# A change to a kernel

A Trainium2 kernel in raw Bass. Each change is traced through the code before it is run; then its result is given, and at the end why.

## The inputs

From the reference program:

~~~python
D_MODEL = 1024
BATCH = 1
SEQ = 512
DEPTH = 1
DEC_BATCH = 1
DEC_SEQ = 32
PAST_LEN = 1024
CHUNK = 64
EPS = 1e-6
H_A = 8
Q_LORA = 384
KV_LORA = 256
NOPE = 64
ROPE = 32
V_A = 64
ROPE_THETA = 10000.0
Q_BLOCK = 128
MLA_SCALE = (NOPE + ROPE) ** -0.5
H_B = 8
DH_B = 64
BAND_PREV = 8
BAND = (BAND_PREV + 1) * CHUNK
WINDOW_B = BAND_PREV * CHUNK
REL_CLIP = 256
BAND_SCALE = DH_B ** -0.5
PEER_HEADS = 8
N_KEYS = 128
N_EXPERTS = N_KEYS * N_KEYS
D_KEY = 256
TOPK = 16
PEER_BLOCK = 128
PLE_DIM = 256
IN_SPLITS = (Q_LORA, KV_LORA, ROPE, H_B * DH_B, H_B * DH_B, H_B * DH_B, D_MODEL, D_MODEL)
IN_COLS = sum(IN_SPLITS)
kernel_name = "hybrid_mla_band_peer_stream_step"
_drawn_inputs = setup_inputs
def setup_inputs(seed: int = 0) -> dict:
    key = jax.random.key(seed)
    ks = iter(jax.random.split(key, 40))
    nrm = lambda shape, s=1.0: jax.random.normal(next(ks), shape, jnp.float32) * s
    gain = lambda shape: 1.0 + nrm(shape, 0.05)
    wb = min(WINDOW_B, PAST_LEN)
    return {
        "x_prompt": nrm((BATCH, SEQ, D_MODEL)),
        "x_sample": nrm((DEC_BATCH, DEC_SEQ, D_MODEL)),
        "cache_latent": nrm((DEPTH, DEC_BATCH, PAST_LEN, KV_LORA)),
        "cache_krope": nrm((DEPTH, DEC_BATCH, PAST_LEN, ROPE)),
        "cache_band_k": nrm((DEPTH, DEC_BATCH, wb, H_B, DH_B)),
        "cache_band_v": nrm((DEPTH, DEC_BATCH, wb, H_B, DH_B)),
        "p_prompt": nrm((DEPTH, BATCH, SEQ, PLE_DIM)),
        "p_sample": nrm((DEPTH, DEC_BATCH, DEC_SEQ, PLE_DIM)),
        "g_mix": gain((DEPTH, D_MODEL)),
        "w_in": nrm((DEPTH, D_MODEL, IN_COLS), D_MODEL ** -0.5),
        "g_q_lora": gain((DEPTH, Q_LORA)),
        "g_kv_lora": gain((DEPTH, KV_LORA)),
        "w_uq": nrm((DEPTH, Q_LORA, H_A * (NOPE + ROPE)), Q_LORA ** -0.5),
        "w_uk": nrm((DEPTH, KV_LORA, H_A, NOPE), KV_LORA ** -0.5),
        "w_uv": nrm((DEPTH, KV_LORA, H_A, V_A), KV_LORA ** -0.5),
        "rel_bias": nrm((DEPTH, H_B, 2 * REL_CLIP + 1), 0.1),
        "w_a_proj": nrm((DEPTH, H_A * V_A, D_MODEL), (H_A * V_A) ** -0.5),
        "w_b_proj": nrm((DEPTH, H_B * DH_B, D_MODEL), (H_B * DH_B) ** -0.5),
        "w_out": nrm((DEPTH, D_MODEL, D_MODEL), D_MODEL ** -0.5),
        "g_ffn": gain((DEPTH, D_MODEL)),
        "w_query": nrm((DEPTH, D_MODEL, PEER_HEADS * D_KEY), D_MODEL ** -0.5),
        "sub_keys": nrm((DEPTH, PEER_HEADS, 2, N_KEYS, D_KEY // 2), (D_KEY // 2) ** -0.5),
        "expert_u": nrm((DEPTH, N_EXPERTS, D_MODEL), D_MODEL ** -0.5),
        "expert_v": nrm((DEPTH, N_EXPERTS, D_MODEL), 0.5),
        "g_ple": gain((DEPTH, D_MODEL)),
        "w_ple_gate": nrm((DEPTH, D_MODEL, D_MODEL), D_MODEL ** -0.5),
        "w_ple_proj": nrm((DEPTH, PLE_DIM, D_MODEL), PLE_DIM ** -0.5),
        "g_final": gain((D_MODEL,)),
    }
def setup_inputs(seed=0):
    import zlib
    import numpy as np
    out = dict(_drawn_inputs(seed))
    spreads = {}
    factors = {'g_q_lora': 4.268, 'rel_bias': 3.13, 'g_ple': 6.317}
    for name, (base, spread) in spreads.items():
        noise = np.random.default_rng([zlib.crc32(name.encode()), seed]).standard_normal(out[name].shape)
        drawn = base * np.exp(spread * noise) if base else spread * noise
        out[name] = __import__('jax').numpy.asarray(drawn.astype(out[name].dtype))
    for name, factor in factors.items():
        out[name] = (out[name] * factor).astype(out[name].dtype)
    return out
~~~

## The kernel

This version passes the check below. Parts that the changes do not touch are left out, as marked.

~~~python
from contextlib import ExitStack
import numpy as np
# ... lines 3 to 8 stand in the diff
AXX = mybir.AxisListType.X
AXXY = mybir.AxisListType.XY
P = 128
D = 1024
KD = D // P
SEQ, SAMP, PAST = 512, 32, 1024
T = SEQ + SAMP
H2 = T // 2
# ... lines 17 to 24 left out
MLA3 = MLAK // 3
NEG = -1e30
REMOVED = -3e38
EPS = 1e-6
QT = SEQ // P
TT = QT + 1
# ... lines 31 to 38 stand in the diff
G_MIX, G_FFN, G_PLE, G_FIN, G_Q, G_KV, G_END = 0, 8, 16, 24, 32, 35, 37
def tensor_wait(nc, k, pe, sem, value):
    pe.wait_ge(sem, value)
    nc.tensor.matmul(k.ps[:, 7, 511:512], k.const[:, C_ONES:C_ONES + P], k.const[:, C_ONES:C_ONES + 1],
                     start=True, stop=True)
def rows_of(tile):
    return P if tile < QT else SAMP
class Core:
    pass
def named_semaphores(nc, ctx, prefix, names):
    return [ctx.enter_context(nc.semaphore(f"{prefix}_{n}")) for n in names.split()]
def rms_norm(nc, k, name, sems, use, base, src, dst, chunks, gain, store=None, stores=0):
    squared, summed, rooted, inverted, normed, stored = sems
    with nc.Block(name) as block:
        @block.scalar
        def _(act):
            for c in range(chunks):
                if c >= 2:
                    act.wait_ge(summed, base + c - 1)
                nc.scalar.activation(k.square[:, c % 2, :], src(c), ACT.Square).then_inc(squared, 1)
            act.wait_ge(summed, base + chunks)
            nc.scalar.activation(k.rstd[:, :].rearrange("p (h t) -> p h t", h=2), k.ps[:, 0:2, 0:H2], ACT.Sqrt,
                                 bias=k.const[:, C_EPS:C_EPS + 1], scale=1.0 / (chunks * P)).then_inc(rooted, 1)
        @block.tensor
        def _(pe):
            for c in range(chunks):
                pe.wait_ge(squared, base + c + 1)
                for h in range(2):
                    last = nc.tensor.matmul(k.ps[:, h, 0:H2], k.const[:, C_ONES:C_ONES + P],
                                            k.square[:, c % 2, h * H2:(h + 1) * H2],
                                            start=c == 0, stop=c == chunks - 1)
                last.then_inc(summed, 1)
        @block.vector
        def _(dve):
            dve.wait_ge(rooted, use + 1)
            nc.vector.reciprocal(k.rstd[:, :], k.rstd[:, :]).then_inc(inverted, 1)
            dve.wait_ge(inverted, use + 1)
            for c in range(chunks):
                nc.vector.scalar_tensor_tensor(out=dst(c), in0=src(c), scalar=k.gain[:, gain + c:gain + c + 1],
                                               in1=k.rstd[:, :], op0=ALU.mult, op1=ALU.mult).then_inc(normed, 1)
        if store is not None:
            @block.sync
            def _(sp):
                sp.wait_ge(normed, base + chunks)
                for out, tile in store:
                    sp.dma_start(out, tile).then_inc(stored, 16)
                sp.wait_ge(stored, 16 * (stores + len(store)))
def accumulate(nc, out, pairs):
    n = len(pairs)
    for j, (lhs, rhs) in enumerate(pairs):
        last = nc.tensor.matmul(out, lhs, rhs, start=j == 0, stop=j == n - 1)
    return last
def load_inputs(nc, k, d):
    with nc.Block("load") as block, nc.semaphore("load_done") as loaded:
        @block.sync
        def _(sp):
            sp.dma_start(k.xT[:, :, :], d["xT"]).then_inc(loaded, 16)
            sp.dma_start(k.const[:, :], d["consts"]).then_inc(loaded, 16)
            sp.dma_start(k.gain[:, :], d["gains"]).then_inc(loaded, 16)
            sp.wait_ge(loaded, 48)
def latent_projection(nc, k, d, a):
    blocks = NQ + NC + 1
    with ExitStack() as ctx:
        w = ctx.enter_context(nc.sbuf_tensor("w_small", [P, 2, KD, P], F32))
        w0_in, w1_in, product, bank_free = named_semaphores(nc, ctx, "lp", "w0_in w1_in product bank_free")
        w_in = [w0_in, w1_in]
        with nc.Block("latent_projection") as block:
            @block.sync
            def _(sp):
                for s in range(2):
                    sp.dma_start(w[:, s], d["w_small"][s]).then_inc(w_in[s], 16)
                with sp.Fori(0, blocks // 2 - 1) as i:
                    for s in range(2):
                        sp.wait_ge(product, i * 4 + 2 * s + 2)
                        sp.dma_start(w[:, s], d["w_small"][bass.ds(i * 2 + (s + 2), 1)].rearrange("o p k m -> p (o k) m")
                                     ).then_inc(w_in[s], 16)
            @block.tensor
            def _(pe):
                pe.sem_inc(bank_free, 4)
                with pe.Fori(0, blocks // 2) as i:
                    for s in range(2):
                        pe.wait_ge(w_in[s], i * 16 + 16)
                        for h in range(2):
                            u = 2 * s + h
                            pe.wait_ge(bank_free, i * 4 + u + 1)
                            accumulate(nc, k.ps[:, u, 0:H2],
                                       [(w[:, s, c, :], k.hT[:, c, h * H2:(h + 1) * H2]) for c in range(KD)]
                                       ).then_inc(product, 1)
            @block.scalar
            def _(act):
                with act.Fori(0, blocks // 2) as i:
                    for s in range(2):
                        for h in range(2):
                            u = 2 * s + h
                            act.wait_ge(product, i * 4 + u + 1)
                            nc.scalar.activation(a.proj[:, bass.ds(i * 2 + s, 1), h * H2:(h + 1) * H2],
                                                 k.ps[:, u:u + 1, 0:H2], ACT.Copy).then_inc(bank_free, 1)
def rotary_key(nc, k, d, a):
    with ExitStack() as ctx:
        loaded, turned, summed, copied, flipped, kept, stored = named_semaphores(
            nc, ctx, "rk", "loaded turned summed copied flipped kept stored")
        with nc.Block("rotary_key") as block:
            @block.sync
            def _(sp):
# ... lines 143 to 147 left out
                sp.wait_ge(copied, 2)
                sp.dma_start(d["o_krope"], a.kdup[0:ROPE, :]).then_inc(stored, 16)
                sp.wait_ge(stored, 16)
            @block.vector
            def _(dve):
                dve.wait_ge(loaded, 64)
                nc.vector.tensor_tensor(a.turn[0:NOPE, :], a.proj[0:NOPE, NQ + NC, :], a.rope[0:NOPE, :],
                                        ALU.mult).then_inc(turned, 1)
                for c in range(NC):
                    nc.vector.tensor_copy(a.keyS[:, c, PAST:MLAK], a.proj[:, NQ + c, SEQ:T])
                dve.wait_ge(copied, 2)
                nc.vector.tensor_copy(a.kdupS[NOPE:P, PAST:MLAK], a.kdup[NOPE:P, SEQ:T]).then_inc(kept, 1)
# ... lines 160 to 173 left out
            def _(act):
                for h in range(2):
                    act.wait_ge(summed, h + 1)
                    nc.scalar.activation(a.kdup[:, h * H2:(h + 1) * H2], k.ps[:, h, 0:H2],
                                         ACT.Copy).then_inc(copied, 1)
                for t in range(TT):
# ... lines 180 to 182 left out
                    nc.scalar.activation(out, k.ps[0:r, 2 + t, 0:KVL], ACT.Copy).then_inc(kept, 1)
class Softmax:
    def __init__(self, nc, k, sems, band, sample_keys):
        self.nc, self.k, self.band, self.sample_keys = nc, k, band, sample_keys
        (self.scored, self.biased, self.peaked, self.exped, self.scaled, self.turned, self.probT, self.mixed,
         self.kept, self.inv_done) = sems
    def rows(self, u):
# ... lines 190 to 288 left out
def softmax_buffers(nc, k, ctx, keys, band):
# ... lines 290 to 292 left out
    k.peak, k.rawpeak, k.total, k.inverse = (
        ctx.enter_context(nc.sbuf_tensor(f"{p}_{n}", [P, 2], F32)) for n in ("peak", "rawpeak", "total", "inverse"))
# ... lines 295 to 298 left out
def band_attention(nc, k, d, a):
    with ExitStack() as ctx:
# ... lines 301 to 307 left out
        wq_in, wk_in, wv_in, cache_in, bias_in, projected, in_sbuf, stored, moved = named_semaphores(
# ... lines 309 to 417 left out
            def _(dve):
                with dve.Fori(0, PAIRS) as p:
                    dve.wait_ge(bias_in, p * 32 + 32)
                    sm.vector(dve, p)
def latent_attention(nc, k, d, a):
    with ExitStack() as ctx:
# ... lines 424 to 436 left out
        def load(sp, p):
            sp.dma_start(wq[:, :, :, :].rearrange("p a k m -> p (a k m)"),
                         d["w_uq"][bass.ds(p, 1)].rearrange("o p m -> p (o m)")).then_inc(w_in, 16)
            sp.dma_start(wk[:, :, :].rearrange("p a m -> p (a m)"),
                         d["w_ukT"][bass.ds(p, 1)].rearrange("o p m -> p (o m)")).then_inc(w_in, 16)
            sp.dma_start(wv[:, :, :, :].rearrange("p a k m -> p (a k m)"),
                         d["w_uv"][bass.ds(p, 1)].rearrange("o p m -> p (o m)")).then_inc(w_in, 16)
        with nc.Block("latent_attention") as block:
            @block.sync
            def _(sp):
                load(sp, 0)
                with sp.Fori(0, PAIRS - 1) as p:
                    sp.wait_ge(lowered, p + 1)
                    load(sp, p + 1)
            @block.tensor
            def _(pe):
                with pe.Fori(0, PAIRS) as p:
# ... lines 454 to 460 left out
                    for hh in range(2):
# ... lines 462 to 465 left out
                        for c in range(NC):
                            for h in range(2):
                                bank = (4 + 4 * hh + 2 * c + h) % 8
# ... lines 469 to 495 left out
                    def values(u):
                        r = sm.rows(u)
                        for c in range(NC):
                            pairs = []
# ... lines 500 to 512 left out
            def _(act):
                with act.Fori(0, PAIRS) as p:
# ... lines 515 to 525 left out
                    def keep(u):
                        r, bank = sm.rows(u), 5 + u % 2
# ... lines 528 to 557 left out
def gated_merge(nc, k, d, a):
    KC = 2 * KD + 2 * PAIRS
    with ExitStack() as ctx:
        w = ctx.enter_context(nc.sbuf_tensor("gm_w", [P, 2, KC, P], F32))
        gate = ctx.enter_context(nc.sbuf_tensor("gm_gate", [P, 2, T], F32))
        w0_in, w1_in, gated, valued, gate_done, term, merged = named_semaphores(
            nc, ctx, "gm", "w0_in w1_in gated valued gate_done term merged")
        w_in = [w0_in, w1_in]
        def load(sp, s, m):
            sp.dma_start(w[:, s], d["w_merge"][bass.ds(m, 1)].rearrange("o p k m -> p (o k) m")).then_inc(w_in[s], 16)
        with nc.Block("gated_merge") as block:
            @block.sync
            def _(sp):
                for s in range(2):
                    load(sp, s, s)
                with sp.Fori(0, KD // 2 - 1) as i:
                    for s in range(2):
                        sp.wait_ge(valued, i * 4 + 2 * s + 2)
                        load(sp, s, i * 2 + (s + 2))
# ... lines 577 to 596 left out
            def _(act):
                with act.Fori(0, KD // 2) as i:
                    for s in range(2):
                        act.wait_ge(merged, i * 2 + s)
                        for b in range(2):
                            act.wait_ge(gated, i * 4 + 2 * s + b + 1)
                            nc.scalar.activation(gate[:, b, :].rearrange("p (h t) -> p h t", h=2),
                                                 k.ps[:, 2 * b:2 * b + 2, 0:H2], ACT.Sigmoid).then_inc(gate_done, 1)
# ... lines 605 to 616 left out
def output_projection(nc, k, d, a):
    with ExitStack() as ctx:
        w = ctx.enter_context(nc.sbuf_tensor("op_w", [P, 2, KD, P], F32))
        w0_in, w1_in, product, bank_free = named_semaphores(nc, ctx, "op", "w0_in w1_in product bank_free")
        w_in = [w0_in, w1_in]
        def load(sp, s, m):
            sp.dma_start(w[:, s], d["w_out"][bass.ds(m, 1)].rearrange("o p k m -> p (o k) m")).then_inc(w_in[s], 16)
        with nc.Block("output_projection") as block:
            @block.sync
            def _(sp):
                for s in range(2):
                    load(sp, s, s)
                with sp.Fori(0, KD // 2 - 1) as i:
                    for s in range(2):
                        sp.wait_ge(product, i * 4 + 2 * s + 2)
                        load(sp, s, i * 2 + (s + 2))
# ... lines 633 to 645 left out
            def _(dve):
                with dve.Fori(0, KD // 2) as i:
                    for s in range(2):
                        for h in range(2):
                            u = 2 * s + h
                            dve.wait_ge(product, i * 4 + u + 1)
                            x = k.xT[:, bass.ds(i * 2 + s, 1), h * H2:(h + 1) * H2]
                            nc.vector.tensor_tensor(x, x, k.ps[:, u:u + 1, 0:H2], ALU.add).then_inc(bank_free, 1)
def retrieve(nc, k, d, f):
    with ExitStack() as ctx:
# ... lines 656 to 658 left out
        rest = ctx.enter_context(nc.sbuf_tensor("r_rest", [P, TT, NK], F32))
# ... lines 660 to 678 left out
        def load(sp, s, m):
            sp.dma_start(w[:, s], d["w_query"][bass.ds(m, 1)].rearrange("o p k m -> p (o k) m")).then_inc(w_in[s], 16)
        with nc.Block("retrieve") as block:
            @block.sync
            def _(sp):
                for s in range(2):
                    load(sp, s, s)
                with sp.Fori(0, HEADS - 1) as i:
                    for s in range(2):
                        sp.wait_ge(scored, i * 2 + s + 1)
                        load(sp, s, i * 2 + (s + 2))
            @block.tensor
            def _(pe):
# ... lines 692 to 708 left out
                pe.wait_ge(step, HEADS * STEPS)
                for j in range(3 * TT):
# ... lines 711 to 714 left out
                    nc.tensor.transpose(k.ps[:, j % 4, 0:r], res[0:r, a, t, :],
                                        k.const[0:r, C_IDENT:C_IDENT + r]).then_inc(turned, 1)
            @block.scalar
            def _(act):
                with act.Fori(0, HEADS) as i:
                    for s in range(2):
                        act.wait_ge(queried, i * 2 + s + 1)
                        act.wait_ge(scored, i * 2)
                        nc.scalar.activation(qT[:, s, :].rearrange("p (h t) -> p h t", h=2),
                                             k.ps[:, 2 * s:2 * s + 2, 0:H2], ACT.Copy).then_inc(q_in_sbuf, 1)
                    for s in range(2):
# ... lines 726 to 729 left out
                        nc.scalar.activation(score[0:SAMP, s, QT, :], k.ps[0:SAMP, 5 + 2 * s, 0:P],
                                             ACT.Copy).then_inc(score_in, 1)
                    act.wait_ge(exp_ready, i + 1)
                    nc.scalar.activation(best[:, :, :], best[:, :, :], ACT.Exp).then_inc(exped, 1)
                for j in range(3 * TT):
                    a, t = j // TT, j % TT
                    act.wait_ge(turned, j + 1)
                    nc.scalar.activation(f.pick[:, a, t * P:t * P + rows_of(t)], k.ps[:, j % 4, 0:rows_of(t)],
                                         ACT.Copy).then_inc(turn_free, 1)
            @block.vector
            def _(dve):
                nc.vector.memset(score[:, :, QT, :], 0.0).then_inc(reset, 1)
                dve.wait_ge(reset, 1)
                dve.sem_inc(score_free, 2)
                with dve.Fori(0, HEADS) as i:
                    n, waits = [0], [0]
                    def done(ins):
                        n[0] += 1
                        ins.then_inc(step, 1)
                    def after():
                        vector_wait(step, i * STEPS + n[0])
                    def vector_wait(sem, value):
                        dve.wait_ge(sem, value)
# ... lines 753 to 801 left out
                    nc.vector.tensor_tensor(best[:, :, :], best[:, :, :],
                                            tot[:, :].unsqueeze(2).to_broadcast([P, TT, TOPK]),
                                            ALU.subtract).then_inc(exp_ready, 1)
                    dve.wait_ge(exped, i + 1)
                    done(nc.vector.tensor_reduce(tot[:, :], best[:, :, :], AXX, ALU.add))
                    after()
                    done(nc.vector.reciprocal(tot[:, :], tot[:, :]))
                    after()
                    done(nc.vector.tensor_tensor(res[:, 2, :, bass.ds(i * TOPK, TOPK)], best[:, :, :],
                                                 tot[:, :].unsqueeze(2).to_broadcast([P, TT, TOPK]), ALU.mult))
# ... lines 812 to 948 stand in the diff
        w = ctx.enter_context(nc.sbuf_tensor("le_w", [P, 2, KD + KP, P], F32))
        pT = ctx.enter_context(nc.sbuf_tensor("le_p", [P, KP, T], F32))
        gate = ctx.enter_context(nc.sbuf_tensor("le_gate", [P, 2, T], F32))
        p_in, w0_in, w1_in, gated, valued, gate_done, term, added = named_semaphores(
            nc, ctx, "le", "p_in w0_in w1_in gated valued gate_done term added")
        w_in = [w0_in, w1_in]
        def load(sp, s, m):
            sp.dma_start(w[:, s], d["w_ple"][bass.ds(m, 1)].rearrange("o p k m -> p (o k) m")).then_inc(w_in[s], 16)
        with nc.Block("layer_embedding") as block:
# ... lines 958 to 967 left out
            def _(pe):
                pe.wait_ge(p_in, 16)
                with pe.Fori(0, KD // 2) as i:
                    for s in range(2):
# ... lines 972 to 976 left out
                        last.then_inc(gated, 1)
# ... lines 978 to 983 left out
            def _(act):
                with act.Fori(0, KD // 2) as i:
                    for s in range(2):
                        act.wait_ge(added, i * 2)
                        act.wait_ge(gated, i * 2 + s + 1)
                        nc.scalar.activation(gate[:, s, :].rearrange("p (h t) -> p h t", h=2),
                                             k.ps[:, 4 * s:4 * s + 2, 0:H2], ACT.Sigmoid).then_inc(gate_done, 1)
            @block.vector
            def _(dve):
                with dve.Fori(0, KD // 2) as i:
                    for s in range(2):
# ... lines 995 to 997 left out
                        nc.vector.tensor_tensor(g, g, k.ps[:, 4 * s + 2:4 * s + 4, 0:H2], ALU.mult).then_inc(term, 1)
                        dve.wait_ge(term, i * 2 + s + 1)
                        x = k.xT[:, bass.ds(i * 2 + s, 1), :]
                        nc.vector.tensor_tensor(x, x, gate[:, s:s + 1, :], ALU.add).then_inc(added, 1)
def stream_step(nc, d):
    with ExitStack() as ctx:
        k = Core()
        def sb(name, shape, dtype=F32, c=ctx):
            return c.enter_context(nc.sbuf_tensor(name, shape, dtype))
        k.ps = ctx.enter_context(nc.psum_tensor("banks", [P, 8, 512], F32))
        k.xT = sb("xT", [P, KD, T])
        k.hT = sb("hT", [P, KD, T])
        k.const = sb("const", [P, C_END])
        k.gain = sb("gain", [P, G_END])
        k.rstd = sb("rstd", [P, T])
        norm_sems = named_semaphores(nc, ctx, "norm", "squared summed rooted inverted normed stored")
        norms = [0, 0, 0]
        def norm(name, src, dst, chunks, gain, store=None):
            with nc.sbuf_tensor(f"{name}_square", [P, 2, T], F32) as k.square:
                rms_norm(nc, k, name, norm_sems, norms[0], norms[1], src, dst, chunks, gain, store, norms[2])
# ... lines 1018 to 1022 left out
        with ExitStack() as mixer:
# ... lines 1024 to 1027 left out
            with ExitStack() as mla:
# ... lines 1029 to 1039 left out
                with nc.sbuf_tensor("turn", [P, T], F32) as a.turn:
                    rotary_key(nc, k, d, a)
                latent_attention(nc, k, d, a)
            band_attention(nc, k, d, a)
            gated_merge(nc, k, d, a)
            output_projection(nc, k, d, a)
        norm("norm_ffn", lambda c: k.xT[:, c, :], lambda c: k.hT[:, c, :], KD, G_FFN)
        with ExitStack() as ffn:
# ... lines 1048 to 1066 stand in the diff
             [(d["o_y"], k.hT[:, :, :])])
def kernel(**inputs):
    import concourse.bacc as bacc
    from concourse.bass_utils import run_bass_kernel_spmd
    x = {n: np.asarray(v) for n, v in inputs.items()}
    def blocks(w):
        kk, m = w.shape
        return np.ascontiguousarray(w.reshape(kk // P, P, m // P, P).transpose(2, 1, 0, 3))
    def feature_major(v):
        return np.ascontiguousarray(v.T.reshape(v.shape[1] // P, P, v.shape[0]).transpose(1, 0, 2))
# ... lines 1077 to 1083 left out
    arrays = {}
# ... lines 1085 to 1088 left out
        arrays[n] = blocks(w_in[:, o[j]:o[j + 1]])
# ... lines 1090 to 1104 left out
    bk = x["cache_band_k"][0, 0].reshape(WIN, PAIRS, P)
    bv = x["cache_band_v"][0, 0].reshape(WIN, PAIRS, P)
    arrays["cache_bkT"] = bk.transpose(1, 2, 0)
    arrays["cache_bv"] = bv.reshape(QT, P, PAIRS, P).transpose(2, 1, 0, 3)
    arrays["cache_bv_kept"] = bv[SAMP:].reshape(WIN - SAMP, PAIRS * P)
    rel = x["rel_bias"][0]
    clip = (rel.shape[1] - 1) // 2
    dist = np.arange(P)[:, None] - (np.arange(WIN + P) - WIN)[None]
    bias = rel[:, np.clip(dist, -clip, clip) + clip]
    bias[:, :64, WIN + 64:] = NEG
# ... lines 1115 to 1121 stand in the diff
    half = ROPE // 2
    freqs = (np.float32(10000.0) ** (-np.arange(half, dtype=np.float32) / np.float32(half))).astype(np.float32)
    pos = np.concatenate([np.arange(SEQ), PAST + np.arange(SAMP)]).astype(np.float32)
    ang = (freqs[:, None] * pos[None]).astype(np.float32)
    cos, sin = np.cos(ang), np.sin(ang)
    arrays["rope"] = np.concatenate([cos, cos, -sin, sin] * 2).astype(np.float32)
    const = np.zeros((P, C_END), np.float32)
    const[:, C_IDENT:C_IDENT + P] = np.eye(P)
    const[:, C_ONES:C_ONES + P] = 1.0
    const[:, C_IOTA:C_IOTA + P] = np.arange(P)
    const[:, C_DUP:C_DUP + P] = np.arange(P)[:, None] % ROPE == np.arange(P)[None] % ROPE
    const[0, C_MASKL:C_MASKL + 64] = 1.0
    const[0, C_MASKR + 64:C_MASKR + P] = NEG
    const[:, C_EPS] = EPS
    arrays["consts"] = const
    outs = {"o_y": [P, KD, T], "o_latent": [P, NC, T], "o_krope": [ROPE, T], "o_bkT": [PAIRS, P, SEQ],
            "o_bkS": [PAIRS, P, WIN], "o_bv": [PAIRS, P, QT, P], "o_bvS": [PAIRS, SAMP, P],
            "o_bvold": [WIN - SAMP, PAIRS * P]}
    nc = bacc.Bacc("TRN2", target_bir_lowering=False, num_devices=1)
    arrays = {n: np.ascontiguousarray(v) for n, v in arrays.items()}
    d = {n: nc.dram_tensor(f"in_{n}", v.shape, mybir.dt.from_np(v.dtype), kind="ExternalInput").ap()
# ... lines 1143 to 1148 stand in the diff
        return v.transpose(2, 1, 0).reshape(v.shape[2], -1)
    y, latent = token_major(r["o_y"]), token_major(r["o_latent"])
    krope = r["o_krope"].T
    band_k = r["o_bkT"].transpose(2, 0, 1).reshape(1, 1, SEQ, HEADS, 64)
    band_kS = r["o_bkS"].transpose(2, 0, 1).reshape(1, 1, WIN, HEADS, 64)
    band_v = r["o_bv"].transpose(2, 1, 0, 3).reshape(1, 1, SEQ, HEADS, 64)
    band_vS = np.concatenate([r["o_bvold"], r["o_bvS"].transpose(1, 0, 2).reshape(SAMP, PAIRS * P)])
    return (y[None, :SEQ], y[None, SEQ:], latent[None, None, :SEQ], krope[None, None, :SEQ], band_k, band_v,
            latent[None, None, SEQ:], krope[None, None, SEQ:], band_kS, band_vS.reshape(1, 1, WIN, HEADS, 64))
~~~

## The check

Each version is built for the chip and then run in the instruction-level simulator with its race detector on. The run must end, and the outputs must be finite and agree with the reference within bounds. A version can fail by a data race, a semaphore race, a deadlock, NaN or inf, wrong values, a read of memory that it has not written, or a refusal by the build. The simulator fills memory that was never written with NaN and refuses most reads of bytes that still belong to an earlier tile. The race detector takes semaphore waits and drains, with what follows from them, as order. Queue order serves between TensorE's matmuls and transposes, except in the row-tile case below; on another engine it does not order a compute instruction's write after an earlier compute instruction's read, whatever the distance. It also counts as data races, when nothing orders them, two engines on one PSUM bank and 32-partition quadrant, reads included; two matmuls from different row tiles of one tiling mode into one bank and quadrant; and two Pool instructions in which different Q7 cores both read or both write the same 16 partitions, the cores being counted from each operand's start partition. A wait on an engine's compute instruction covers its earlier compute instructions. Most reads of SBUF or PSUM bytes last written under another tensor's name are refused, padding included.

## Change 1, to the kernel above

~~~diff
--- before.py
+++ after.py
@@ -3,6 +3,7 @@
 import concourse.bass as bass
 from concourse import mybir
 F32 = mybir.dt.float32
+F32R = mybir.dt.float32r
 U32 = mybir.dt.uint32
 ALU = mybir.AluOpType
 ACT = mybir.ActivationFunctionType
@@ -31,8 +32,6 @@
 NK = 128
 TOPK = 16
 UNITS = 2 * QT + 1
-GPASS = 2
-IP = NK // GPASS
 GB = 2
 GT = 8
 C_IDENT, C_ONES, C_IOTA, C_DUP, C_MASKL, C_MASKR, C_EPS, C_END = 0, 128, 256, 384, 512, 640, 768, 769
@@ -812,137 +811,236 @@
                     after()
                     assert n[0] == STEPS, n[0]
 STEPS = 3 * 4 * TT + TT + 3 + 2 * (2 * TT + 1) + 4
-def gate_matrix(nc, k, f, sems, g):
-    hot, product, bank_free = sems
-    groups = T // GT
-    first = C_IOTA + g * IP
-    base = g * groups
-    with nc.Block(f"gate_matrix{g}") as block:
+def split_activations(nc, k, f):
+    with nc.Block("split_activations") as block, nc.semaphore("sa_high") as high, nc.semaphore("sa_low") as low:
+        @block.scalar
+        def _(act):
+            for c in range(KD):
+                nc.scalar.activation(f.hH[:, c, :], k.hT[:, c, :], ACT.Copy).then_inc(high, 1)
         @block.vector
         def _(dve):
-            with dve.Fori(0, groups // 2) as i:
-                for s in range(2):
-                    dve.wait_ge(product, i * 2 + (base + s))
-                    for j in range(GT):
-                        t = bass.ds(i * (2 * GT) + (s * GT + j), 1)
-                        nc.vector.tensor_scalar(f.hotJ[:, s, j, :], k.const[:, C_IOTA:C_IOTA + NK], f.pick[:, 1, t],
-                                                None, ALU.is_equal)
-                        last = nc.vector.tensor_scalar(f.hotI[:, s, j, :], k.const[:, first:first + IP],
-                                                       f.pick[:, 0, t], f.pick[:, 2, t], ALU.is_equal, ALU.mult)
-                    last.then_inc(hot, 1)
-        @block.tensor
-        def _(pe):
-            if g == 0:
-                pe.sem_inc(bank_free, 4)
-            with pe.Fori(0, groups // 4) as i:
-                for s in range(4):
-                    pe.wait_ge(hot, i * 4 + (base + s + 1))
-                    pe.wait_ge(bank_free, i * 4 + (base + s + 1))
-                    for j in range(GT):
-                        last = nc.tensor.matmul(k.ps[:, s, j * IP:(j + 1) * IP], f.hotJ[:, s % 2, j, :],
-                                                f.hotI[:, s % 2, j, :], start=True, stop=True)
-                    last.then_inc(product, 1)
-        @block.scalar
-        def _(act):
-            with act.Fori(0, groups // 4) as i:
-                for s in range(4):
-                    act.wait_ge(product, i * 4 + (base + s + 1))
-                    nc.scalar.activation(f.gates[:, :, bass.ds(i * (4 * GT) + s * GT, GT)],
-                                         k.ps[:, s, :].rearrange("p (t i) -> p i t", t=GT),
-                                         ACT.Copy).then_inc(bank_free, 1)
-def expert_pass(nc, k, d, f, sems, g):
-    u_in, v_in, hidden, activated, weighted, mixed, added = sems
-    n = IP // GB
-    HU = 2 * GB
-    YU = 2 * KD
-    hb, yb, lb = g * n * HU, g * n * YU, g * n * 16
-    def halves(h):
-        return slice(h * H2, (h + 1) * H2)
-    with nc.Block(f"expert_pass{g}") as block:
-        @block.sync
-        def _(sp):
-            def load(s, b):
-                sp.dma_start(f.u[:, s], d["u"][bass.ds(b * GB + (g * IP + s), 1)].rearrange("o p k m -> p (o k) m")
-                             ).then_inc(u_in[s], 16)
-            for s in range(GB):
-                load(s, 0)
-            with sp.Fori(0, n - 1) as b:
+            for c in range(KD):
+                dve.wait_ge(high, c + 1)
+                nc.vector.tensor_tensor(f.hL[:, c, :], k.hT[:, c, :], f.hH[:, c, :].bitcast(F32),
+                                        ALU.subtract).then_inc(low, 1)
+def gate_matrix(nc, k, f, d, stored):
+    GROUPS = P // GT
+    HB = GT // 2
+    with ExitStack() as ctx:
+        hotJ = ctx.enter_context(nc.sbuf_tensor("hotJ", [P, 2, GT, NK], F32))
+        hotI = ctx.enter_context(nc.sbuf_tensor("hotI", [P, 2, GT, NK], F32))
+        stage = [ctx.enter_context(nc.sbuf_tensor(f"stage{j}", [P, NK, P], F32)) for j in range(2)]
+        second, first, gated, used, copied = named_semaphores(nc, ctx, "gx", "second first gated used copied")
+        def chunks():
+            return [(t, t * GROUPS, rows_of(t) // GT) for t in range(TT)]
+        with nc.Block("gate_matrix") as block:
+            @block.vector
+            def _(dve):
+                iota = k.const[:, C_IOTA:C_IOTA + NK].unsqueeze(1).to_broadcast([P, GT, NK])
+                with dve.Fori(0, T // GT // 2) as i:
+                    for s in range(2):
+                        tokens = bass.ds(i * (2 * GT) + s * GT, GT)
+                        dve.wait_ge(used, i * 2 + s + 1)
+                        nc.vector.tensor_tensor(hotI[:, s], f.pick[:, 0, tokens].unsqueeze(2).to_broadcast([P, GT, NK]),
+                                                iota, ALU.is_equal).then_inc(first, 1)
+                        nc.vector.tensor_tensor(hotJ[:, s], f.pick[:, 1, tokens].unsqueeze(2).to_broadcast([P, GT, NK]),
+                                                iota, ALU.is_equal).then_inc(second, 1)
+            @block.gpsimd
+            def _(pool):
+                with pool.Fori(0, T // GT // 2) as i:
+                    for s in range(2):
+                        tokens = bass.ds(i * (2 * GT) + s * GT, GT)
+                        pool.wait_ge(first, i * 2 + s + 1)
+                        nc.gpsimd.tensor_tensor(hotI[:, s], hotI[:, s],
+                                                f.pick[:, 2, tokens].unsqueeze(2).to_broadcast([P, GT, NK]),
+                                                ALU.mult).then_inc(gated, 1)
+            @block.tensor
+            def _(pe):
+                pe.sem_inc(used, 2)
+                with pe.Fori(0, T // GT // 2) as i:
+                    for s in range(2):
+                        pe.wait_ge(second, i * 2 + s + 1)
+                        pe.wait_ge(gated, i * 2 + s + 1)
+                        for j in range(GT):
+                            if j % HB == 0:
+                                bank = 2 * s + j // HB
+                                pe.wait_ge(copied, i * 4 + bank + 1)
+                            last = nc.tensor.matmul(k.ps[:, bank, (j % HB) * NK:(j % HB + 1) * NK], hotJ[:, s, j, :],
+                                                    hotI[:, s, j, :], start=True, stop=True)
+                        last.then_inc(used, 1)
+            @block.scalar
+            def _(act):
+                act.sem_inc(copied, 4)
+                for t, g0, groups in chunks():
+                    if t >= 2:
+                        act.wait_ge(stored, 16 * (t - 1))
+                    with act.Fori(0, groups // 2) as i:
+                        for s in range(2):
+                            act.wait_ge(used, i * 2 + (g0 + s + 3))
+                            for q in range(2):
+                                nc.scalar.activation(stage[t % 2][:, :, bass.ds(i * (2 * GT) + (s * GT + q * HB), HB)],
+                                                     k.ps[:, 2 * s + q, :].rearrange("p (t i) -> p i t", t=HB),
+                                                     ACT.Copy).then_inc(copied, 1)
+            @block.sync
+            def _(sp):
+                for t, g0, groups in chunks():
+                    sp.wait_ge(copied, 4 + 2 * (g0 + groups))
+                    sp.dma_start(d["gates"][:, :, t * P:t * P + rows_of(t)].rearrange("i j t -> j i t"),
+                                 stage[t % 2][:, :, 0:rows_of(t)]).then_inc(stored, 16)
+                sp.wait_ge(stored, 16 * (TT - 2))
+def expert_pass(nc, k, d, f, stored):
+    n = NK // GB
+    HU, YU = 2 * GB, 2 * KD
+    with ExitStack() as ctx:
+        u = ctx.enter_context(nc.sbuf_tensor("ex_u", [P, GB, D], F32))
+        v = ctx.enter_context(nc.sbuf_tensor("ex_v", [P, GB, D], F32))
+        gate = ctx.enter_context(nc.sbuf_tensor("ex_gate", [P, GB, T], F32))
+        hid = ctx.enter_context(nc.sbuf_tensor("ex_hidden", [P, GB, T], F32))
+        uH, uL, vH, vL = (ctx.enter_context(nc.sbuf_tensor(f"ex_{x}", [P, GB, D], F32R)) for x in ("uH", "uL", "vH", "vL"))
+        wH, wL = (ctx.enter_context(nc.sbuf_tensor(f"ex_{x}", [P, 2, GB, T], F32R)) for x in ("wH", "wL"))
+        (u0, u1, v0, v1, g0, g1, u_high, u_low, v_high, v_low, hidden, activated, gated, rounded, weighted,
+         hidden_free, mixed, added) = named_semaphores(
+            nc, ctx, "ex", "u0 u1 v0 v1 g0 g1 u_high u_low v_high v_low hidden activated gated rounded weighted "
+            "hidden_free mixed added")
+        u_in, v_in, g_in = (u0, u1), (v0, v1), (g0, g1)
+        def halves(h):
+            return slice(h * H2, (h + 1) * H2)
+        with nc.Block("expert_pass") as block:
+            @block.sync
+            def _(sp):
+                def load(x, name, sem, b, s):
+                    sp.dma_start(x[:, s, :], d[name][bass.ds(b * GB + s, 1)].rearrange("o p m -> p (o m)")
+                                 ).then_inc(sem[s], 16)
+                for x, name, sem in ((u, "u", u_in), (v, "v", v_in)):
+                    for s in range(GB):
+                        load(x, name, sem, 0, s)
+                sp.wait_ge(stored, 16 * TT)
                 for s in range(GB):
-                    sp.wait_ge(hidden, b * HU + (hb + 2 * s + 2))
-                    load(s, b + 1)
-        @block.gpsimd
-        def _(pool):
-            def load(s, b):
-                pool.dma_start(f.v[:, s], d["v"][bass.ds(b * GB + (g * IP + s), 1)].rearrange("o p m -> p (o m)")
-                               ).then_inc(v_in[s], 16)
-            for s in range(GB):
-                load(s, 0)
-            with pool.Fori(0, n - 1) as b:
-                pool.wait_ge(mixed, b * YU + (yb + YU))
+                    load(gate, "gates", g_in, 0, s)
+                with sp.Fori(0, n - 1) as b:
+                    for s in range(GB):
+                        sp.wait_ge(u_low, b * GB + s + 1)
+                        load(u, "u", u_in, b + 1, s)
+                    for s in range(GB):
+                        sp.wait_ge(gated, b * GB + s + 1)
+                        load(gate, "gates", g_in, b + 1, s)
+                    for s in range(GB):
+                        sp.wait_ge(v_low, b * GB + s + 1)
+                        load(v, "v", v_in, b + 1, s)
+            @block.scalar
+            def _(act):
+                def split_u(b, s):
+                    act.wait_ge(u_in[s], b * 16 + 16)
+                    nc.scalar.activation(uH[:, s, :], u[:, s, :], ACT.Copy).then_inc(u_high, 1)
+                def split_v(b, s):
+                    act.wait_ge(v_in[s], b * 16 + 16)
+                    nc.scalar.activation(vH[:, s, :], v[:, s, :], ACT.Copy).then_inc(v_high, 1)
+                def step(b, first=False, final=False):
+                    for s in range(GB):
+                        act.wait_ge(hidden_free, b * GB + s + 1)
+                        for h in range(2):
+                            act.wait_ge(hidden, b * HU + 2 * s + h + 1)
+                            nc.scalar.activation(hid[:, s, halves(h)], k.ps[:, 2 * s + h, 0:H2],
+                                                 ACT.Gelu).then_inc(activated, 1)
+                        if not final:
+                            split_u(b + 1, s)
+                    if not first:
+                        act.wait_ge(mixed, b * YU)
+                        for s in range(GB):
+                            split_v(b, s)
                 for s in range(GB):
-                    load(s, b + 1)
-        @block.tensor
-        def _(pe):
-            def hide(b, first):
+                    split_u(0, s)
                 for s in range(GB):
-                    pe.wait_ge(u_in[s], b * 16 + (lb + 16))
-                    for h in range(2):
-                        if not first:
-                            pe.wait_ge(activated, b * HU + (hb + 2 * s + h + 1 - HU))
-                        accumulate(nc, k.ps[:, 2 * s + h, 0:H2],
-                                   [(f.u[:, s, c, :], k.hT[:, c, halves(h)]) for c in range(KD)]).then_inc(hidden, 1)
-            def mix(b):
-                pe.wait_ge(weighted, b * HU + (hb + 2 * HU))
-                for s in range(GB):
-                    pe.wait_ge(v_in[s], b * 16 + (lb + 16))
-                for c in range(KD):
-                    for h in range(2):
-                        y = 2 * c + h
-                        pe.wait_ge(added, b * YU + (yb + y + 1))
-                        for s in range(GB):
-                            last = nc.tensor.matmul(k.ps[:, 4 + y % 4:5 + y % 4, 0:H2], f.v[:, s, c * P:(c + 1) * P],
-                                                    f.gates[:, bass.ds(b * GB + s, 1), halves(h)],
-                                                    start=s == 0, stop=s == GB - 1)
-                        last.then_inc(mixed, 1)
-            if g == 0:
+                    split_v(0, s)
+                act.sem_inc(hidden_free, GB)
+                step(0, first=True)
+                with act.Fori(1, n - 1) as b:
+                    step(b)
+                step(n - 1, final=True)
+            @block.gpsimd
+            def _(pool):
+                def low(x, xH, xL, high, sem, b, s):
+                    pool.wait_ge(high, b * GB + s + 1)
+                    nc.gpsimd.tensor_tensor(xL[:, s, :], x[:, s, :], xH[:, s, :].bitcast(F32),
+                                            ALU.subtract).then_inc(sem, 1)
+                def low_u(b):
+                    for s in range(GB):
+                        low(u, uH, uL, u_high, u_low, b, s)
+                def low_v(b):
+                    for s in range(GB):
+                        low(v, vH, vL, v_high, v_low, b, s)
+                low_u(0)
+                low_v(0)
+                low_u(1)
+                with pool.Fori(1, n - 1) as b:
+                    low_u(b + 1)
+                    low_v(b)
+                low_v(n - 1)
+            @block.tensor
+            def _(pe):
+                def hide(b, first=False):
+                    for s in range(GB):
+                        pe.wait_ge(u_low, b * GB + s + 1)
+                        for h in range(2):
+                            if not first:
+                                pe.wait_ge(activated, b * HU + (2 * s + h + 1 - HU))
+                            pairs = []
+                            for c in range(KD):
+                                rows = slice(c * P, (c + 1) * P)
+                                pairs += [(uH[:, s, rows], f.hH[:, c, halves(h)]), (uH[:, s, rows], f.hL[:, c, halves(h)]),
+                                          (uL[:, s, rows], f.hH[:, c, halves(h)])]
+                            accumulate(nc, k.ps[:, 2 * s + h, 0:H2], pairs).then_inc(hidden, 1)
+                def mix(b, parity):
+                    pe.wait_ge(weighted, b * GB + GB)
+                    pe.wait_ge(v_low, b * GB + GB)
+                    for c in range(KD):
+                        rows = slice(c * P, (c + 1) * P)
+                        for h in range(2):
+                            y = 2 * c + h
+                            pe.wait_ge(added, b * YU + y + 1)
+                            pairs = []
+                            for s in range(GB):
+                                high, low = wH[:, parity, s, halves(h)], wL[:, parity, s, halves(h)]
+                                pairs += [(vH[:, s, rows], high), (vH[:, s, rows], low), (vL[:, s, rows], high)]
+                            accumulate(nc, k.ps[:, 4 + y % 4, 0:H2], pairs).then_inc(mixed, 1)
                 pe.sem_inc(added, 4)
-            hide(0, True)
-            with pe.Fori(0, n - 1) as b:
-                hide(b + 1, False)
-                mix(b)
-            mix(n - 1)
-        @block.scalar
-        def _(act):
-            if g == 0:
-                act.sem_inc(weighted, HU)
-            with act.Fori(0, n) as b:
-                for s in range(GB):
-                    for h in range(2):
-                        j = 2 * s + h
-                        act.wait_ge(hidden, b * HU + (hb + j + 1))
-                        act.wait_ge(weighted, b * HU + (hb + j + 1))
-                        nc.scalar.activation(f.act[:, s:s + 1, halves(h)], k.ps[:, j:j + 1, 0:H2],
-                                             ACT.Gelu).then_inc(activated, 1)
-        @block.vector
-        def _(dve):
-            def weight(b):
-                for s in range(GB):
-                    for h in range(2):
-                        dve.wait_ge(activated, b * HU + (hb + 2 * s + h + 1))
-                        w = f.gates[:, bass.ds(b * GB + s, 1), halves(h)]
-                        nc.vector.tensor_tensor(w, w, f.act[:, s:s + 1, halves(h)], ALU.mult).then_inc(weighted, 1)
-            def add(b):
-                for c in range(KD):
-                    for h in range(2):
-                        y = 2 * c + h
-                        dve.wait_ge(mixed, b * YU + (yb + y + 1))
-                        x = k.xT[:, c:c + 1, halves(h)]
-                        nc.vector.tensor_tensor(x, x, k.ps[:, 4 + y % 4:5 + y % 4, 0:H2], ALU.add).then_inc(added, 1)
-            weight(0)
-            with dve.Fori(0, n - 1) as b:
-                weight(b + 1)
-                add(b)
-            add(n - 1)
+                hide(0, first=True)
+                with pe.Fori(0, n - 2, 2) as b:
+                    for j in range(2):
+                        hide(b + (j + 1))
+                        mix(b + j, j)
+                hide(n - 1)
+                mix(n - 2, 0)
+                mix(n - 1, 1)
+            @block.vector
+            def _(dve):
+                def weigh(b, parity):
+                    for s in range(GB):
+                        dve.wait_ge(activated, b * HU + 2 * s + 2)
+                        dve.wait_ge(g_in[s], b * 16 + 16)
+                        nc.vector.tensor_tensor(hid[:, s, :], hid[:, s, :], gate[:, s, :], ALU.mult).then_inc(gated, 1)
+                        dve.wait_ge(gated, b * GB + s + 1)
+                        nc.vector.tensor_copy(wH[:, parity, s, :], hid[:, s, :]).then_inc(rounded, 1)
+                        dve.wait_ge(rounded, b * GB + s + 1)
+                        nc.vector.tensor_tensor(wL[:, parity, s, :], hid[:, s, :], wH[:, parity, s, :].bitcast(F32),
+                                                ALU.subtract).then_inc(weighted, 1)
+                        dve.wait_ge(weighted, b * GB + s + 1)
+                        dve.sem_inc(hidden_free, 1)
+                def add(b):
+                    for c in range(KD):
+                        for h in range(2):
+                            y = 2 * c + h
+                            dve.wait_ge(mixed, b * YU + y + 1)
+                            x = k.xT[:, c, halves(h)]
+                            nc.vector.tensor_tensor(x, x, k.ps[:, 4 + y % 4, 0:H2], ALU.add).then_inc(added, 1)
+                weigh(0, 0)
+                with dve.Fori(0, n - 2, 2) as b:
+                    for j in range(2):
+                        weigh(b + (j + 1), 1 - j)
+                        add(b + j)
+                weigh(n - 1, 1)
+                add(n - 2)
+                add(n - 1)
 def layer_embedding(nc, k, d):
     KP = 256 // P
     with ExitStack() as ctx:
@@ -1048,19 +1146,11 @@
             f = Core()
             f.pick = sb("pick", [P, 3, T], c=ffn)
             retrieve(nc, k, d, f)
-            f.gates = sb("gates", [P, IP, T], c=ffn)
-            gate_sems = named_semaphores(nc, ffn, "gate", "hot product bank_free")
-            u0, u1, v0, v1, *rest = named_semaphores(nc, ffn, "ex", "u0 u1 v0 v1 hidden activated weighted mixed added")
-            for g in range(GPASS):
-                with ExitStack() as c:
-                    f.hotJ = sb(f"hotJ{g}", [P, 2, GT, NK], c=c)
-                    f.hotI = sb(f"hotI{g}", [P, 2, GT, IP], c=c)
-                    gate_matrix(nc, k, f, gate_sems, g)
-                with ExitStack() as c:
-                    f.u = sb(f"u{g}", [P, GB, KD, P], c=c)
-                    f.v = sb(f"v{g}", [P, GB, D], c=c)
-                    f.act = sb(f"act{g}", [P, GB, T], c=c)
-                    expert_pass(nc, k, d, f, [[u0, u1], [v0, v1], *rest], g)
+            with nc.semaphore("gates_stored") as stored:
+                gate_matrix(nc, k, f, d, stored)
+                f.hH, f.hL = (ffn.enter_context(nc.sbuf_tensor(n, [P, KD, T], F32R)) for n in ("hH", "hL"))
+                split_activations(nc, k, f)
+                expert_pass(nc, k, d, f, stored)
         norm("norm_ple", lambda c: k.xT[:, c, :], lambda c: k.hT[:, c, :], KD, G_PLE)
         layer_embedding(nc, k, d)
         norm("norm_final", lambda c: k.xT[:, c, :], lambda c: k.hT[:, c, :], KD, G_FIN,
@@ -1115,7 +1205,7 @@
     arrays["bias"] = bias.reshape(PAIRS, 2, P, WIN + P).transpose(0, 2, 1, 3)
     dist = (WIN + np.arange(SAMP))[:, None] - np.arange(BANDK)[None]
     arrays["biasS"] = rel[:, np.clip(dist, -clip, clip) + clip].reshape(PAIRS, 2 * SAMP, BANDK)
-    arrays["u"] = x["expert_u"][0].reshape(NK, NK, KD, P).transpose(0, 3, 2, 1)
+    arrays["u"] = x["expert_u"][0].reshape(NK, NK, KD, P).transpose(0, 3, 2, 1).reshape(NK, P, D)
     arrays["v"] = x["expert_v"][0].reshape(NK, NK, D)
     arrays["gains"] = np.concatenate([columns(x[n].reshape(-1)) for n in
                                       ("g_mix", "g_ffn", "g_ple", "g_final", "g_q_lora", "g_kv_lora")], 1)
@@ -1143,6 +1233,7 @@
          for n, v in arrays.items()}
     for n, shape in outs.items():
         d[n] = nc.dram_tensor(n, shape, F32, kind="ExternalOutput").ap()
+    d["gates"] = nc.dram_tensor("gates_scratch", [NK, NK, T], F32, kind="Internal").ap()
     stream_step(nc, d)
     r = run_bass_kernel_spmd(nc, [{f"in_{n}": v for n, v in arrays.items()}], core_ids=[0]).results[0]
     def token_major(v):
~~~

### Trace

**Step 1. The hunks.**
- `F32R` is added. `GPASS` and `IP` go.
- `split_activations` is new: ACT writes `f.hH`, DVE writes `f.hL`, with semaphores `high` and `low`.
- `gate_matrix` is rewritten: `hotJ`, `hotI`, two `stage` buffers of [128,128,128], PSUM banks 0-3, semaphores `second first gated used copied`, and the outer `stored`. The matrix goes to DRAM `gates`.
- `expert_pass` is rewritten: raw `u`, `v`, `gate`, `hid`, the F32R halves, banks 0-3 for hidden and 4-7 for mixing, 18 semaphores.
- `stream_step`: `gate_matrix`, then `hH`/`hL` allocated, then `split_activations`, then `expert_pass`.
- Host: `u` is reshaped to [NK, P, D]. `gates_scratch` [128,128,544] is an internal DRAM tensor.

**Step 2. Hot rows.** DVE waits `used` at `i * 2 + s + 1`. PE adds 2 first, so groups 0 and 1 pass at 1 and 2. Group 2 waits 3, which is the last matmul of group 0. The last group, 67 (i=33, s=1), waits 68 = 2 + 66, so group 65 has been consumed. Pool waits `first` and multiplies `hotI[:, s]` in place. PE waits both `second` and `gated`, so `used` also covers Pool's access before DVE overwrites the slot. Pool touches SBUF only.

**Step 3. Banks 0-3.** Four matmuls of 128 fp32 fill 2048 bytes, one bank. PE waits `copied` at `i * 4 + bank + 1`: 1 to 4 are met by `act.sem_inc(copied, 4)`, and 5 needs the first copy of bank 0. ACT waits `used` at `i * 2 + (g0 + s + 3)`: group 0 needs 3 (2 plus one completion), group 16 needs 19, group 67 needs 70 = 2 + 68. A read never meets a write in one bank. Every matmul has `start=True` and none accumulates, so cleared bits do no harm.

**Step 4. Values and shape.** `ps[j, (t i)]` is viewed as `p i t` and copied to `stage[j, i, t]`. The DMA sends it to `gates[i, j, t]` through `"i j t -> j i t"`. The last dimension is contiguous: 512-byte runs, 128 for the tail. Each engine gets about 8*128 runs, far below 65,535. The indices agree with the later `d["gates"][b * GB + s]`.

**Step 5. Space during `gate_matrix`.** The printed standing tensors are 17408+17408+3076+148+2176+6528 = 46744 bytes. The hot pair takes 16384 and the stages 131072, for 194200 in all. The usable size is about 212992, so this fits with roughly 18 KiB left.

**Step 6. Stage reuse.** Is stage 0 free when chunk 2 writes it? ACT runs `act.wait_ge(stored, 16 * (t - 1))`, which is 16 for t=2. SP issues store 0 at `copied` 36 and store 1 at 68, without waiting for store 0 in between. Both add 16 to `stored`. The Trainium skill's DMA page warns that two DMAs in flight on one semaphore can fill each other's count, and asks for one semaphore per in-flight slot. The value 16 could therefore mix increments of both stores. This needs store 0 (8 MiB) to be still moving after the whole of chunk 1 has been computed. The suspicion stays open as a possible semaphore race.

**Step 7. The end of `gate_matrix`.** SP issues store 4 at `copied` 4 + 2*68 = 140, then runs `sp.wait_ge(stored, 16 * (TT - 2))`, which is 48. Five stores add 80 in all. Even with perfectly ordered completions, 48 covers stores 0, 1 and 2 only. Store 3 reads `stage[1]` and store 4 reads `stage[0][:, :, 0:32]`, and either may still be reading. No other engine in this block waits above 48. The `ExitStack` then gives back `hotJ`, `hotI`, `stage0` and `stage1`.

**Step 8. Who takes those bytes?** `hH` and `hL` are 17408 each, opened right after. With offsets from the end of the standing tensors, the old layout is hotJ 0-8192, hotI 8192-16384, stage0 16384-81920, stage1 81920-147456. In the same place `hH` covers 0-17408 and `hL` 17408-34816, so the end of `hH` and all of `hL` lie on stage 0. `split_activations` writes `hH` on ACT with no wait, and `hL` on DVE after `high` only. Neither waits on `stored`. SP's queue position after issuing store 4 is not its completion, and a drain of a compute engine does not finish these stores. Tail columns 0:32 of each 512-byte row of stage 0 are being read by store 4 where `hL` lands.

**Step 9. Does the later wait close it?** `sp.wait_ge(stored, 16 * TT)` in `expert_pass` stands after the first `u` and `v` loads and guards only the gate loads. The `u`/`v` loads at 34816-51200 also write over stage 0 before it. The expert tensors (75264 bytes) end at 110080, inside stage 1 as well. Could another placement avoid this? Outside the stages only about 212800 - 46744 - 131072, so about 35000 bytes, exist, against 110080 needed, so some new tensors must overlap the stages. The write-after-read on stage memory is unordered.

**Step 10. Hidden side of `expert_pass`.** `split_u(b+1, s)` follows `hidden` of both halves of s, and PE had waited `u_low`, so the old `uH` and `uL` are finished. SP reloads `u` after `u_low`, which covers ACT's read through `u_high`. `hidden_free` starts at 2: b=0 waits 1 and 2, b=1 waits 3 and 4, and DVE adds after `weighted`. Banks 0-3 are reused after `activated`.

**Step 11. Mixing side.** PE's loop over b = 0,2,...,60 hides 1 to 62 and mixes 0 to 61; the tail does hide 63, mix 62 and 63. `weigh(b+2)` rewrites the parity that `mix(b)` read, after `add(b)` waited all 16 of its `mixed` counts. `split_v(b)` waits `mixed` at 16b. SP's order u, gate, v asks only for events that follow loads already issued, so no cycle appears. `added` starts at 4 for banks 4-7.

**Step 12. Operands.** The F32R tiles are written as F32R by ACT, DVE or Pool, and the high ones are read back by `bitcast(F32)`. The three-product form keeps high*high, high*low and low*high. The moving width is 272. GpSimd has no PSUM operand. Nothing printed refuses these.

**Step 13. Weighing.** The arithmetic and the expert pipeline hold. Two faults stand on `stored`. The mixed count at the value 16 is met earlier in program order, but depends on two stores overlapping. The release of the stage buffers at 48 of 80, followed by unguarded writes to `hH` and `hL`, is unordered on every schedule. The forecast is a data race between the stores still reading `stage` and the writes to the reused SBUF, with a semaphore race as the runner-up.

Verdict before the run: it fails with a data race (chance of passing: 8 in 100).

### Result

The version failed with a semaphore race.

~~~text
SemaphoreRace: SP (I-2887) increments semaphore 180:gates_stored from 16 to 32 and is not ordered after Activation (I-2752)'s wait for it >= 16, which can be met by SP (I-2885) (incremented it to 16) and also by this update: on hardware the wait may pass after either.
~~~

## Trying a fix

Step 6 found this fault: ACT's `gates_stored` >= 16 before chunk 2 can be met by store 0 or store 1 (16 to 32). The repair must complete each store before the next is issued. Its last wait, 80, also mends step 7's short 48; separate semaphores would need more edits.

~~~diff
--- before.py
+++ after.py
@@ -888,5 +888,5 @@
                     sp.dma_start(d["gates"][:, :, t * P:t * P + rows_of(t)].rearrange("i j t -> j i t"),
                                  stage[t % 2][:, :, 0:rows_of(t)]).then_inc(stored, 16)
-                sp.wait_ge(stored, 16 * (TT - 2))
+                    sp.wait_ge(stored, 16 * (t + 1))
 def expert_pass(nc, k, d, f, stored):
     n = NK // GB
~~~

Increments of store t+1 now follow all those of store t, so ACT's waits at 16, 32 and 48 each name finished stores. ACT may still fill the other stage during a store. SP waits only for a DMA already issued, so no cycle arises, and no space or semaphore is added. The last wait holds the block until all five stores end. The remaining risk is a fault in the expert pass that this one hid; its counts recount correctly. Chance of passing: 88 in 100.

The patched version passed the check.

The pass confirms that the one moved wait removes the reported race; the patched version was not run on a chip, and no run tested step 7's fault alone. The patch cures the fault but gives up two stores in flight. "The repair must complete each store before the next is issued" is too strong: for the reported race one semaphore per stage buffer would do too, and the closing waits would then have to cover all five stores. The later `sp.wait_ge(stored, 16 * TT)` is now redundant.

## Why change 1 failed

An increment that a wait did not count is safe when it is ordered after the wait, or after the increments that the wait counted. Store 1's increments had neither order. The Trainium skill's DMA page gives the chip's reason: up to 16 engines each post +1, so two unfinished stores can make up the count together. Before the change the gates stayed in SBUF in `f.gates`, with no store to wait for.

The trace in hindsight. Step 6 found the pair of stores and the value, but left it open, and step 13 ranked it second because it "depends on two stores overlapping". That measured the fault by timing. The detector asks whether store 1's increments are ordered after the wait or after the increments that it counted. SP issues store 1 once `copied` reaches 68, which ACT supplies before it reaches the wait, and nothing made SP wait for store 0. The race is therefore reported whatever the durations. Step 13 noted that it stands earlier in the program than the release of the stages, and still did not let that decide.

Step 7's second fault holds by the printed arithmetic: the closing wait asked 48 of 80, and later tensors take the stage bytes. No run reported it. The patched version does not have it, since its last wait in the loop reaches 80.

To carry over. When several DMAs share one semaphore, check for each wait whether a later DMA on it can be issued both before that wait has passed and before the DMAs that it counts have finished. If it can, that is a semaphore race however long the DMAs take.
